# A change to a kernel

A Trainium2 kernel in raw Bass. Each change is traced through the code before it is run; then its result is given, and at the end why.

## The inputs

From the reference program:

~~~python
D_MODEL = 2048
BATCH = 1
SEQ = 512
DEPTH = 1
D_MIX = D_MODEL
NSA_HEADS = 8
NSA_KV_HEADS = 2
NSA_GROUP = NSA_HEADS // NSA_KV_HEADS
NSA_HEAD_DIM = 128
NSA_WIDTH = NSA_HEADS * NSA_HEAD_DIM
NSA_KV_WIDTH = NSA_KV_HEADS * NSA_HEAD_DIM
CMP_BLOCK = 32
CMP_STRIDE = 16
SLC_BLOCK = 64
SLC_TOP_N = 16
WINDOW = 512
SLC_QBLK = 64
WIN_QBLK = 128
RWKV_WIDTH = D_MIX - NSA_WIDTH
RWKV_HEAD_DIM = 64
RWKV_HEADS = RWKV_WIDTH // RWKV_HEAD_DIM
DECAY_LORA = 64
AAA_LORA = 64
SHIFT_COLS = 3 * RWKV_WIDTH + DECAY_LORA + AAA_LORA
NUM_BUCKETS = 32
MAX_DISTANCE = 1024
NORM_EPS = 1e-6
RWKV_GN_EPS = 64e-5
COL_Q = NSA_WIDTH
COL_KV = 6 * NSA_KV_WIDTH
COL_GATE = 3 * NSA_HEADS
COL_ZA = NSA_WIDTH
COL_ZB = RWKV_WIDTH
IN_COLS = COL_Q + COL_KV + COL_GATE + COL_ZA + SHIFT_COLS + COL_ZB
DEPTH_2 = 2
CHUNK = 64
Q_BLOCK = 128
N_MIXERS = 2
EPS = 1e-6
A_HEADS = 16
A_NOPE = 128
A_ROPE = 64
A_QK = A_NOPE + A_ROPE
A_V = 128
A_Q_LORA = 512
A_KV_LORA = 512
A_WIDTH = A_HEADS * A_V
def setup_inputs(seed=0):
    out = dict(first_inputs(seed))
    for name, value in second_inputs(seed + 1).items():
        if name != "x":
            out[name + "_2"] = value
    return out
def setup_inputs(seed=0):
    import zlib
    import numpy as np
    out = dict(_drawn_inputs(seed))
    spreads = {}
    factors = {'cmp_pos_k': 8.0,
     'rwkv_ln_b': 3.672,
     'a_norm_2': 8.0,
     'a_q_norm_2': 8.0,
     'a_kv_norm_2': 8.0,
     'a_q_gain_2': 8.0,
     'a_k_gain_2': 8.0,
     'b_norm_2': 4.89,
     'b_q_gain_2': 8.0,
     'b_k_gain_2': 8.0,
     'b_lambda_q2_2': 36.07,
     'b_lambda_k2_2': 9.693,
     'b_subln_2': 178.058,
     'b_lambda_q1_2': 2.824,
     'b_lambda_k1_2': 5.071}
    for name, (base, spread) in spreads.items():
        noise = np.random.default_rng([zlib.crc32(name.encode()), seed]).standard_normal(out[name].shape)
        drawn = base * np.exp(spread * noise) if base else spread * noise
        out[name] = __import__('jax').numpy.asarray(drawn.astype(out[name].dtype))
    for name, factor in factors.items():
        out[name] = (out[name] * factor).astype(out[name].dtype)
    return out
~~~

## The kernel

This version passes the check below. Parts that the changes do not touch are left out, as marked.

~~~python
from contextlib import ExitStack, contextmanager
import numpy as np
import concourse.bass as bass
from concourse import mybir
F32 = mybir.dt.float32
F32R = mybir.dt.float32r
I32 = mybir.dt.int32
ALU = mybir.AluOpType
ACT = mybir.ActivationFunctionType
AX = mybir.AxisListType.X
P = 128
T = 512
TB = T // P
D = 2048
KT = D // P
# ... lines 16 to 18 left out
NH, NKV, HD = 8, 2, 128
# ... lines 20 to 37 left out
BH = 8
# ... lines 39 to 63 left out
    swap = np.zeros((P, P))
# ... lines 65 to 121 left out
class Kernel:
    def __init__(self, nc, ctx, dram):
# ... lines 124 to 128 left out
        self.XH = self.sb("XH", [P, KT, T], F32R)
        at.append(aligned(nc))
        self.XL = self.sb("XL", [P, KT, T], F32R)
# ... lines 132 to 135 left out
        self.C = self.sb("C", [P, nconst])
# ... lines 137 to 141 left out
        self.PSB = [ctx.enter_context(nc.psum_tensor(f"PS{i}", [P, T], F32)) for i in range(8)]
# ... lines 143 to 195 left out
    def prm(self, name, i=0):
        return self.PRM[:, bass.ds(i + PC[name], 1)]
# ... lines 198 to 266 left out
                    last = nc.tensor.transpose(k.PSB[c % 4][:, b * P:(b + 1) * P], X[:, b, c * P:(c + 1) * P], k.c("ident"))
# ... lines 268 to 270 left out
                last = nc.tensor.transpose(k.PSB[7][:, b * P:(b + 1) * P], rows[:, b, :], k.c("ident"))
# ... lines 272 to 281 left out
def norm(k, n, gain, src=None, dst=0, add=False, ahead=None, prefetch=None):
# ... lines 283 to 285 left out
    SQ = (sq0, sq1)
    bank = k.PSB[6]
    y_in, sq_in, sq_used, st, sr, ri, tn, th, tl, tp = k.norm_sems
# ... lines 289 to 369 left out
        self.raw, self.high, self.low = k.RAWR, k.WHR, k.WLR
        self.s_in = [k.sem(f"{tag}_w_in{j}") for j in range(4)]
        self.s_high, self.s_low, self.s_used = (k.sem(f"{tag}_w_{x}") for x in ("high", "low", "used"))
# ... lines 373 to 375 left out
    def add(self, w, c0, k0, nk, width=P):
# ... lines 377 to 382 left out
    def used(self, eng, n):
        if n in self.by:
            self.by[n](eng)
        else:
            eng.wait_ge(self.s_used, sum(1 for m in range(n + 1) if m not in self.by))
# ... lines 388 to 399 left out
    def split_high(self, act, n):
        if n >= len(self.units):
            return
        act.wait_ge(self.s_in[n % 4], self.units[n][3])
        if n >= 4:
            self.used(act, n - 4)
        self.nc.scalar.activation(self.shaped(self.high, n), self.shaped(self.raw, n), ACT.Copy).then_inc(self.s_high, 1)
    def split_low(self, dve, n):
        if n >= len(self.units):
            return
        dve.wait_ge(self.s_high, n + 1)
        self.nc.vector.tensor_tensor(self.shaped(self.low, n), self.shaped(self.raw, n), f32(self.shaped(self.high, n)), ALU.subtract).then_inc(self.s_low, 1)
    def matmuls(self, pe, n, bank, xh, xl, k0, start, stop, part=None):
# ... lines 413 to 415 left out
        mm = self.nc.tensor.matmul
        out = bank[0:width, :]
        high, low = self.shaped(self.high, n), self.shaped(self.low, n)
# ... lines 419 to 427 left out
        mm = self.nc.tensor.matmul
# ... lines 429 to 442 left out
        mm = self.nc.tensor.matmul
        high, low = self.shaped(self.high, n), self.shaped(self.low, n)
# ... lines 445 to 450 left out
    def tokens(self, pe, n, bank, blocks, xh, xl, k0, start=True, stop=True):
        _, nk, width, _ = self.units[n]
        pe.wait_ge(self.s_low, n + 1)
        mm = self.nc.tensor.matmul
        high, low = self.shaped(self.high, n), self.shaped(self.low, n)
# ... lines 456 to 468 left out
    order = [("cmp", c, c * P) for c in (KC0, KC0 + 1, VC0, VC0 + 1)]
# ... lines 470 to 498 left out
def nsa(k, st, tiles, ntile, res_out):
    nc, d = k.nc, k.d
    B, C = k.PSB, k.c
    room = Room(k, 8 * T)
    E = room.tiles(NH)
    PTS = room.tiles(2 * TB)
    PT = [PTS[:, br * TB:(br + 1) * TB, :] for br in range(2)]
    W1 = PTS.rearrange("p a t -> p (a t)").rearrange("p (l e) -> p l e", e=P)
    VTF = room.take(4 * TB * HD)
    VT = VTF.rearrange("p (r g b d) -> p r g b d", r=2, g=NKV, b=TB)
    FB = VTF[:, 0:T + P]
    KK = room.tiles(4).rearrange("p (r g) t -> p r g t", r=2)
    KV = [room.tiles(3), room.tiles(3)]
    HL, Q = KV[0][:, 0:2, :], KV[1][:, 0:2, :]
    Z, EV, S = room.tiles(2), room.tiles(2), room.tiles(3)
    PTC, TM = room.take(T), room.take(T)
    VC, KCT = room.take(NKV * HD), room.take(NKV * NCMP)
    G = room.take(TB * NGATE).rearrange("p (b n) -> p b n", n=NGATE)
    MX, SIGM, HB, CST = room.take(24), room.take(NKV * NCMP), room.take(NKV * NCMP), room.take(1)
# ... lines 518 to 536 left out
    evac_d, a_sig = k.sem("nsa_evacuated"), k.sem("nsa_sigmoid")
# ... lines 538 to 575 left out
            def store(t):
                sp.wait_ge(evac_d, t + 1)
                j = features.index(t) % 2
                sp.dma_start(k.PROJ[tiles[t][1], :, :], EV[:, j, :]).then_inc(ev_out[j], 16)
# ... lines 580 to 665 left out
                    last = nc.tensor.transpose(B[2 + n % 2][:, tb * P:tb * P + rows], src[0:rows, tb * P:(tb + 1) * P], C("ident")[0:rows, 0:rows])
# ... lines 667 to 686 left out
                    last = nc.tensor.transpose(B[2 + n % 2][0:w, kb * P:(kb + 1) * P], S[:, n % 3, kb * P:kb * P + w], C("ident"))
# ... lines 688 to 755 left out
            def high(h):
                act.wait_ge(s_out, h + 1)
                if h:
                    act.wait_ge(o_spill, 32 * h)
                A(r32(HL[:, 0, :]), TM, ACT.Copy).then_inc(s_xh, 1)
# ... lines 761 to 887 left out
            def output(h):
                dve.wait_ge(s_pv, 3 * h + 3)
                dve.wait_ge(evac_d, where[ZA0 + h] + 1)
                if h:
                    dve.wait_ge(s_xl, h)
                TTn(TM, B[4 + h % 2][:, :], Z[:, h % 2, :], ALU.mult).then_inc(s_out, 1)
# ... lines 894 to 930 left out
        self.order = {e: {n: j + 1 for j, n in enumerate(names)} for e, names in order.items()}
# ... lines 932 to 942 left out
def rwkv(k, st, tiles, first, OU):
# ... lines 944 to 948 left out
    AR = take(2 * T).rearrange("p (j t) -> p j t", t=T)
# ... lines 950 to 959 left out
    DT, RB = L, SQN
    EW, EWI, EWP = (flat[:, n * T:(n + 1) * T] for n in range(3))
    X = take(T).rearrange("p (c f) -> p c f", f=CH)
    SQ = take(T)
# ... lines 964 to 969 left out
    RQ = take(4 * 2 * TB).rearrange("p (n b e) -> p n b e", n=4, e=2)
# ... lines 971 to 974 left out
    C, B = k.c, k.PSB
# ... lines 976 to 984 left out
    S = Marks(k, "rwkvs",
              pool=[f"lot{l}" for l in levels],
              pe=[f"{x}{h}{l}" for l in levels[:-1] for x in "xt" for h in halves] + ["uv"] + [f"{x}{h}{NL - 1}" for x in "xt" for h in halves] + ["pt0", "pt1", "gt0", "h0", "gt1", "h1", "q", "y"] + [f"s{c}" for c in range(1, NCH - 1)] + ["yf"],
              act=[f"xc{h}{l}" for l in levels for h in halves] + ["uvc", "ptc0", "ptc1"],
              dve=[f"ta{h}{l}" for l in levels for h in halves] + ["gti", "hb", "qt"] + [f"su{c}" for c in range(1, NCH - 1)])
# ... lines 990 to 993 left out
    evac_d, a_sig, o_spill, x_back, xa_back = (k.sem("rwkv_" + x) for x in ("evacuated", "sigmoid", "spilled", "x_back", "xa_back"))
# ... lines 995 to 1011 left out
    def blk(b):
        return slice(b * P, (b + 1) * P)
# ... lines 1014 to 1041 left out
            def store(t):
                sp.wait_ge(evac_d, t - first + 1)
                m = (t - first) % 2
                sp.dma_start(k.PROJ[tiles[t][1], :, :], EV[:, m, :]).then_inc(s_store[m], 16)
# ... lines 1046 to 1137 left out
            def key_sums(i):
                N.wait(pe, i, "act.sqk", "act.sga")
                for b in range(TB):
                    last = mm(B[6][:, 2 * b:2 * b + 2], SQN[:, blk(b)], C("cmask"), start=True, stop=True)
                N.did(last, "pe", "ss")
# ... lines 1143 to 1146 left out
                    last = nc.tensor.transpose(B[7][:, blk(b)], RB[:, blk(b)], C("ident"))
# ... lines 1148 to 1253 left out
                    last = nc.tensor.transpose(B[6][:, blk(b)], VB[:, blk(b)], C("ident"))
# ... lines 1255 to 1363 left out
            def root(i):
                N.wait(act, i, "dve.nmax")
                N.did(A(RQ[:, 1, :, :], RQ[:, 0, :, :], ACT.Sqrt), "act", "root")
# ... lines 1367 to 1393 left out
            def out_root(i):
                E.wait(act, i, "dve.ve")
                E.did(A(RQ[:, 3, :, :], RQ[:, 2, :, :], ACT.Sqrt), "act", "vsqrt")
# ... lines 1397 to 1514 left out
            def key_means(i):
                N.wait(dve, i, "pe.ss")
                N.did(TS(RQ[:, 0, :, :], B[6][:, 0:2 * TB].rearrange("p (b e) -> p b e", e=2), 1e-24, None, ALU.max), "dve", "nmax")
            def key_recip(i):
                N.wait(dve, i, "act.root")
                N.did(V.reciprocal(RQ[:, 0, :, :], RQ[:, 1, :, :]), "dve", "nrec")
# ... lines 1521 to 1747 left out
        V = self.k.nc.vector
# ... lines 1749 to 1759 left out
        V, ANG, KF, KI = self.k.nc.vector, self.ANG, self.KF, self.KI
# ... lines 1761 to 1773 left out
        V, ANG, KF = self.k.nc.vector, self.ANG, self.KF
# ... lines 1775 to 1786 left out
def first_out_units(st, w):
    order = [(n, 0) for n in range(4)] + [(n, 1) for n in range(4)] + [(n, h) for n in range(4, KT) for h in range(2)]
    return {(n, h): st.add(w, n * P, 8 * h, 8) for n, h in order}
def mixed_out(k, st, OU, angles):
    nc = k.nc
    Y = k.AR[:, 8 * T:24 * T].rearrange("p (c t) -> p c t", t=T)
    SQ, ACC = k.STG, k.AR[:, 30 * T:31 * T]
# ... lines 1794 to 1853 left out
def latent_units(st, w, wq, wkv, w_out):
    KU, QRU, QNU, VU, OU, AU = {}, {}, {}, {}, {}, {}
# ... lines 1856 to 1860 left out
        OU[n, h] = st.add(w_out, n * P, 8 * (1 - h), 8)
# ... lines 1862 to 1864 left out
    for t in range(2, 25):
        for h in range(2):
            if t == KPE_TILE:
                rope = w[8 * P * h:8 * P * h + 8 * P, 2 * A_LORA:2 * A_LORA + 64]
                AU[t, h] = st.pieces(8, [(rope, 64), (rope, 64)])
            else:
# ... lines 1871 to 1877 stand in the diff
        KU[i] = kv_unit(i, 0)
        VU[i - 1] = kv_unit(i - 1, P)
        QRU[i] = q_unit(i, AV, 64)
        QNU[i] = q_unit(i, 0, AV)
# ... lines 1882 to 1886 left out
def latent(k, st, units, res_out):
    nc, d = k.nc, k.d
    B, C = k.PSB, k.c
# ... lines 1890 to 1900 left out
    KN, QN = ([tiles(2) for _ in halves] for _ in range(2))
    QRG, KR, SQ, SWS = tiles(2), tiles(2), tiles(3), take(T)
    XA, XB = (x[:, 0:8, :] for x in (k.XHF, k.XLF))
    S_ = XA[:, 0:4, :].rearrange("p (j e) t -> p j e t", j=2)
    Z = [XA[:, 4:6, :], XA[:, 6:8, :]]
    PT = XB[:, 0:4, :].rearrange("p a t -> p (a t)").rearrange("p (e b q) -> p e b q", e=2, b=TB)
    VT = XB[:, 4:6, :].rearrange("p a t -> p (a t)").rearrange("p (b n) -> p b n", b=TB)
    HI = XB[:, 6:8, :]
    KPR, RSA = (k.AR[:, n * T:(n + 1) * T] for n in (30, 31))
    RM, RS, RQ = take(24, 1), take(16, 1), [take(8, 1), take(8, 1)]
    MX, GK, KPC = take(12, 1), take(1, 1), take(TB, 1)
    DM, COS, SIN = k.angles()
# ... lines 1913 to 1919 left out
    RT = [COS, SIN] + [DM[:, b, :] for b in range(TB)]
    SQO, ACC = k.STG, KPR
    NHI = [k.XHT[c] for c in range(8)] + [k.XLT[c] for c in range(8)]
    NLO = [k.ARR[:, c, :] for c in range(KT)]
    SB, TBK, OB, FB, MB = B[0:2], B[2:4], B[4], B[5:7], B[7]
    OBK = (MB, FB[0], FB[1])
    AU, KU, QRU, QNU, VU, OU = units
# ... lines 1927 to 1933 left out
    S = Marks(k, "mlas", pe=[f"s{u}" for u in steps], dve=[f"{x}{u}{e}" for u in steps for e in heads for x in "bm"], act=[f"x{u}{e}" for u in steps for e in heads])
    R = Marks(k, "mlat", dve=[f"{x}{u}{e}" for u in steps for e in heads for x in "rp"], pe=[f"t{u}{e}" for u in steps for e in heads], act=[f"c{u}{e}" for u in steps for e in heads])
    for i in range(NP):
        st.by[KU[i]] = lambda eng, i=i: N.wait(eng, i, "pe.k1")
        st.by[QRU[i]] = lambda eng, i=i: N.wait(eng, i, "pe.qr")
        st.by[QNU[i]] = lambda eng, i=i: N.wait(eng, i, "pe.qn1")
        st.by[VU[i]] = lambda eng, i=i: V_.wait(eng, i, "pe.b")
    O = Marks(k, "mlao", pe=["v0", "v1"], dve=["o0", "o1", "lo"], act=["hi"])
    kp_q, kp_s, kp_m, kp_c, gk = (k.sem("kpe_" + x) for x in ("square", "step", "mul", "sums", "gains"))
    a_evac, a_sig, a_sq, a_sum, a_mean, a_root, a_rec, a_norm, a_hi, a_lo = (k.sem("lat_" + x) for x in (
# ... lines 1944 to 1951 left out
    o_spill, x_back = k.sem("mla_out_spilled"), k.sem("mla_x_back")
# ... lines 1953 to 1956 left out
    def blk(b):
        return slice(b * P, (b + 1) * P)
# ... lines 1959 to 1965 left out
    with nc.Block() as block:
# ... lines 1967 to 1997 left out
            def store(n):
                sp.wait_ge(o_evac, n + 1)
                sp.dma_start(k.RESD[n, :, :], RT[n % 6]).then_inc(rt_out[n % 6], 16)
# ... lines 2001 to 2040 left out
        def _(pe):
            mm = nc.tensor.matmul
            ident = C("ident")
            def key(i, e):
                if i:
                    N.wait(pe, i - 1, ("dve.sws", "dve.cq1")[e])
                else:
                    pe.wait_ge(kp_s, 4)
                    pe.wait_ge(a_lo, 8)
                N.did(st.features(pe, KU[i], FB[e][:, :], e * P, CH_, CL, 4), "pe", f"k{e}")
            def sums(src, at, n=1):
                for tb in steps:
                    last = mm(MB[:, at + tb * n:at + (tb + 1) * n], src[:, blk(tb)], C("cmask") if n == 2 else C("ones", 0, 1), start=True, stop=True)
                return last
            def key_sums(i):
                N.wait(pe, i, "act.sk1")
                N.wait(pe, i - 1, "dve.meanq")
                if i == 0:
                    pe.wait_ge(kp_c, 1)
                sums(SQ[:, 0, :], 0)
                N.did(sums(SQ[:, 1, :], TB), "pe", "kn")
            def key_factors(i, e):
                N.wait(pe, i, f"dve.dg{e}")
                if i:
                    V_.wait(pe, i - 1, f"act.{'ab'[e]}")
                N.did(mm(FB[e][:, :], C("ones"), SQ[:, e, :], start=True, stop=True), "pe", f"rk{e}")
            def rotary(i):
                N.wait(pe, i, "dve.kr0")
                N.did(st.features(pe, QRU[i], FB[0][:, :], 0, CH_, CL, 0), "pe", "qr")
            def query(i, e):
                if e:
                    N.wait(pe, i, "dve.cq0")
                else:
                    N.wait(pe, i, "dve.kr1")
                N.did(st.features(pe, QNU[i], FB[1][:, :], e * P, CH_, CL, 0), "pe", f"qn{e}")
            def swap(i):
                N.wait(pe, i, "dve.qg", "act.sqr")
                N.did(mm(FB[0][:, :], C("swap"), QRG[:, i % 2, :], start=True, stop=True), "pe", "sw")
            def rotary_sums(i):
                N.wait(pe, i, "act.sqr")
                N.did(sums(SQ[:, 2, :], 4 * TB, 2), "pe", "qrs")
            def query_sums(i):
                N.wait(pe, i, "act.sq1")
                sums(SQ[:, 0, :], 2 * TB)
                N.did(sums(SQ[:, 1, :], 3 * TB), "pe", "qns")
# ... lines 2086 to 2127 left out
            def out_unit(n, h, part=None):
# ... lines 2129 to 2158 left out
            def mean_square(c):
                pe.wait_ge(a_sq, c + 1)
                mm(SB[c // 4][:, :], C("ones"), SQ[:, c % 3, :], start=(c % 4 == 0), stop=(c % 4 == 3)).then_inc(a_sum, 1)
            def rotary_key():
                pe.wait_ge(kp_q, 1)
                for tb in steps:
                    last = mm(MB[:, tb:tb + 1], SQ[:, 2, blk(tb)], C("cmask", 0, 1), start=True, stop=True)
                last.then_inc(kp_m, 1)
            def rotary_key_swap():
# ... lines 2168 to 2176 stand in the diff
                tile(t)
                for f in after.get(t, ()):
# ... lines 2179 to 2230 left out
        def _(act):
            A = nc.scalar.activation
            def key_square(i, e):
                N.wait(act, i, f"dve.ck{e}")
                N.wait(act, i - 1, "pe.qns")
                N.did(A(SQ[:, e, :], KN[i % 2][:, e, :], ACT.Square), "act", f"sk{e}")
            def rotary_square(i):
                N.wait(act, i, "dve.qg")
                N.wait(act, i - 1, "pe.qrs")
                N.did(A(SQ[:, 2, :], FB[0][:, :], ACT.Square), "act", "sqr")
            def query_square(i, e):
                N.wait(act, i, f"dve.cq{e}", f"pe.rk{e}")
                N.did(A(SQ[:, e, :], QN[i % 2][:, e, :], ACT.Square), "act", f"sq{e}")
            def root(i, x):
                at = 0 if x == "k" else 2 * TB
                N.wait(act, i, "dve.mean" + x)
                N.did(A(RS[:, at:at + 2 * TB], RM[:, at:at + 2 * TB], ACT.Sqrt), "act", "root" + x)
# ... lines 2248 to 2251 left out
            def exps(i, u):
# ... lines 2253 to 2265 left out
            def high(i):
# ... lines 2267 to 2284 left out
            def sigmoid(t):
# ... lines 2286 to 2294 left out
            def rotary_key_square():
                act.wait_ge(a_evac, KPE_TILE + 1)
                act.wait_ge(a_sum, 8)
                A(SQ[:, 2, :], KPR, ACT.Square).then_inc(kp_q, 1)
            def square_and_high(n):
                act.wait_ge(h_add, n + 1)
                A(k.XHT[n], k.RES[:, n, :], ACT.Copy, scale=k.prm("a_norm", n)).then_inc(h_hi, 1)
                if n >= 2:
# ... lines 2303 to 2311 stand in the diff
            for n in range(KT):
                square_and_high(n)
# ... lines 2314 to 2388 left out
        def _(dve):
            V = nc.vector
            TTn, STT, TS = V.tensor_tensor, V.scalar_tensor_tensor, V.tensor_scalar
            def do(name, ins):
                N.did(ins, "dve", name)
            def key_copy(i, e):
                N.wait(dve, i, f"pe.k{e}")
                S.wait(dve, i - 2, "pe.s3")
                do(f"ck{e}", V.tensor_copy(KN[i % 2][:, e, :], FB[e][:, :]))
            def query_copy(i, e):
                N.wait(dve, i, f"pe.qn{e}")
                S.wait(dve, i - 2, "pe.s3")
                do(f"cq{e}", V.tensor_copy(QN[i % 2][:, e, :], FB[1][:, :]))
            def key_means(i):
                N.wait(dve, i, "pe.kn")
                kpc = KPC.unsqueeze(1).broadcast_to([P, 2, TB])
                do("meank", STT(out=RM[:, 0:2 * TB].rearrange("p (e b) -> p e b", e=2), in0=MB[:, 0:2 * TB].rearrange("p (e b) -> p e b", e=2), scalar=1.0 / QK, in1=kpc, op0=ALU.mult, op1=ALU.add))
            def key_diagonals(i):
                N.wait(dve, i, "act.rootk")
                do("reck", V.reciprocal(RS[:, 0:2 * TB], RS[:, 0:2 * TB]))
                N.wait(dve, i, "dve.reck")
                for e in heads:
                    r = RS[:, e * TB:(e + 1) * TB].unsqueeze(2).broadcast_to([P, TB, P])
                    do(f"dg{e}", TTn(SQ[:, e, :].rearrange("p (b t) -> p b t", t=P), C("ident").unsqueeze(1).broadcast_to([P, TB, P]), r, ALU.mult))
            def keys(i):
                for e in heads:
                    N.wait(dve, i, f"pe.rk{e}")
                    x = KN[i % 2][:, e, :]
                    do(f"kg{e}", STT(out=x, in0=x, scalar=GK, in1=FB[e][:, :], op0=ALU.mult, op1=ALU.mult))
                    do(f"kr{e}", TTn(KR[rows(e), i % 2, :], KPR[rows(e), :], FB[e][rows(e), :], ALU.mult))
            def rotary_gain(i):
                N.wait(dve, i, "pe.qr")
                S.wait(dve, i - 2, "pe.s3")
                do("qg", TS(QRG[:, i % 2, :], FB[0][:, :], k.prm("q_gain", 1), None, ALU.mult))
            def rotary_turn(i):
                x = QRG[:, i % 2, :]
                N.wait(dve, i, "pe.sw")
                do("sws", TTn(SWS, FB[0][:, :], SIN, ALU.mult))
                do("qc", TTn(x, x, COS, ALU.mult))
                N.wait(dve, i, "dve.qc")
                do("qa", TTn(x, x, SWS, ALU.add))
# ... lines 2430 to 2452 left out
            def scale(i, u):
# ... lines 2454 to 2460 left out
            def output(i, j):
                O.wait(dve, i, f"pe.v{j}")
                if j == 0:
                    dve.wait_ge(z_in[i % 2], 16 * (i // 2) + 16)
                z = Z[i % 2][:, :, half(j)]
                O.did(TTn(z, OB[:, :].rearrange("p (e q) -> p e q", e=2), z, ALU.mult), "dve", f"o{j}")
# ... lines 2467 to 2475 left out
            def out_evac(n):
                st.used(dve, OU[n, 0])
                dve.wait_ge(rt_in[n % 6], 16 * (n // 6) + 16)
                TTn(RT[n % 6], OBK[n % 3][:, :], RT[n % 6], ALU.add).then_inc(o_evac, 1)
# ... lines 2480 to 2528 left out
            def rotary_key():
                dve.wait_ge(kp_m, 2)
                TS(KPC, MB[:, 0:TB], 1.0 / QK, EPS, ALU.mult, ALU.add).then_inc(kp_c, 1)
                TTn(SWS, FB[0][:, :], SIN, ALU.mult).then_inc(kp_s, 1)
# ... lines 2533 to 2536 left out
                dve.wait_ge(kp_s, 4)
# ... lines 2538 to 2546 stand in the diff
            residual(0)
# ... lines 2548 to 2617 left out
            for n in range(KT):
                for u in range(last, OU[n, 0] + 4):
                    st.split_low(dve, u)
                last = max(last, OU[n, 0] + 4)
                if n:
                    out_low(n - 1)
# ... lines 2624 to 2629 stand in the diff
        for c0 in (BQ0, BK0):
            for c in range(2):
                for half in (0, 8):
                    st.add(w, (c0 + 2 * h + c) * P, half, 8)
        for q in range(4):
            st.add(w, (BV0 + 2 * h) * P, 4 * q, 4, 2 * P)
# ... lines 2636 to 2642 stand in the diff
    B, C = k.PSB, k.c
    HALF = range(2)
    NS = 2 * TB
    XH, XL, ACC = carry
    U0, OU = units
    NPU = 16 * BH
# ... lines 2649 to 2658 left out
    QN, KN = ([tiles(2, 3) for _ in range(2)] for _ in range(2))
    S_ = take(6 * T, 3).rearrange("p (j c t) -> p j c t", c=2, t=T)
    TM = tiles(2, 3)
    DM, PT = tiles(TB), tiles(TB)
    Z = [tiles(2, 1) for _ in HALF]
    VT = [take(2 * T, 1).rearrange("p (b n) -> p b n", b=TB) for _ in HALF]
    SQ, HL = tiles(2, 2), tiles(4, 2)
    RB, RS = ACC, k.AR[:, 31 * T:32 * T]
    o[2], ends[2] = 32 * T, ARENA
    RQM, RQ, MX, LM = take(16, 2), [take(8, 2), take(8, 2)], take(36, 2), take(8, 2)
# ... lines 2669 to 2672 left out
    PI, CI = PT[:, 0, :].bitcast(I32), PT[:, 1, :].bitcast(I32)
    PF, CF, ANG = PT[:, 2, :], PT[:, 3, :], TM[:, 0, :]
    RT = [QN[0][:, 0, :], QN[0][:, 1, :], KN[0][:, 0, :], KN[0][:, 1, :]]
# ... lines 2676 to 2681 stand in the diff
    pos_in, pos_s = s("b_pos_in"), s("b_pos_step")
    p_scores, p_turned, p_values, p_osq, p_qsum, p_ksum, p_rk, p_v, p_lam, p_ot = (s("d_pe_" + x) for x in (
# ... lines 2684 to 2691 stand in the diff
    for p in range(BH):
        st.by[U0 + 16 * p + 11] = lambda eng, p=p: eng.wait_ge(p_v, 2 * p + 2)
    def blk(b):
        return slice(b * P, (b + 1) * P)
    def slope(h):
# ... lines 2697 to 2702 stand in the diff
    with nc.Block() as block:
        @block.sync
        def _(sp):
            pp = d["positions_2"]
            sp.dma_start(PI, pp[0:1, :].broadcast_to([P, T])).then_inc(pos_in, 16)
            with nc.allow_non_contiguous_dma(reason="512 positions, one a partition"):
                sp.dma_start(PQI, pp[0, :].rearrange("(b p) -> p b", p=P)).then_inc(pos_in, 16)
            def spill(b):
                sp.wait_ge(v_lo, 2 * b + 2)
                for x in HALF:
                    sp.dma_start(OUTD[x][2 * b:2 * b + 2, :, :].rearrange("c p t -> p c t"), HL[:, 2 * x:2 * x + 2, :]).then_inc(o_spill, 16)
            for p in range(BH):
                for i in range(16):
# ... lines 2716 to 2724 stand in the diff
            def res_tile(n):
                if n >= 4:
                    sp.wait_ge(v_evac, NPU // 2 + n - 3)
                sp.dma_start(RT[n % 4], k.RESD[n, :, :]).then_inc(rt_in[n % 4], 16)
            def store(n):
                sp.wait_ge(a_oc, n + 1)
                sp.dma_start(d["out"][0, :, n * P:(n + 1) * P].rearrange("(b p) c -> p b c", p=P), OC[n % 2]).then_inc(o_done[n % 2], 16)
            for n in range(4):
                res_tile(n)
# ... lines 2734 to 2744 stand in the diff
        @block.tensor
        def _(pe):
# ... lines 2747 to 2760 left out
            def turned(a, u):
# ... lines 2762 to 2764 left out
                for b in range(TB):
                    last = nc.tensor.transpose(TBK[:, blk(b)], S_[:, nth(a, u) % 3, 0, blk(b)], C("ident"))
                last.then_inc(p_turned, 1)
            def values(b):
                pe.wait_ge(a_pt, TB * b + TB)
                pe.wait_ge(v_evac, evacs(b, 5))
# ... lines 2771 to 2780 stand in the diff
                if b + 1 < BH:
                    pe.wait_ge(a_root, b + 2)
                else:
                    pe.wait_ge(a_oroot, b)
                for j in HALF:
                    last = mm(MB[:, :], C("ones"), TM[:, j, :], start=(j == 0), stop=(j == 1))
                last.then_inc(p_osq, 1)
            def sums(p, n, x0, done):
# ... lines 2789 to 2793 left out
                for c in HALF:
                    for b in range(TB):
                        at = n * NS + c * TB + b
                        last = mm(MB[:, at:at + 1], SQ[:, c, blk(b)], C("ones", 0, 1), start=True, stop=True)
                last.then_inc(done, 1)
            def key_factors(p):
# ... lines 2800 to 2806 stand in the diff
                    if u == 0:
                        pe.wait_ge(v_evac, evacs(p, 2 + c))
                    last = st.tokens(pe, U0 + 16 * p + 8 + u, FB[c], (2 * c, 2 * c + 1), XH, XL, 4 * u, u == 0, u == 3)
# ... lines 2810 to 2813 left out
            def row_norm():
                mm(OB[0][:, :], C("ones"), ACC, start=True, stop=True).then_inc(p_rs, 1)
# ... lines 2816 to 2831 stand in the diff
                    pe.wait_ge(a_oc, n)
                for b in range(TB):
                    last = nc.tensor.transpose(TBK[:, blk(b)], OT[n % 2][:, blk(b)], C("ident"))
                last.then_inc(p_ot, 1)
            row_norm()
            for p in range(BH):
# ... lines 2838 to 2857 left out
                if p == 0:
                    pe.wait_ge(a_lam, 1)
                sums(p, 0, 0, p_qsum)
                value_unit(p, 0)
                value_unit(p, 1)
                if a >= 0:
# ... lines 2864 to 2874 stand in the diff
            a, b = BH - 1, BH - 2
            scores(a, 0)
# ... lines 2877 to 2879 left out
            out_sums(b)
            scores(a, 2)
# ... lines 2882 to 2899 stand in the diff
            Ac = nc.scalar.activation
            def exps(a, u):
                g = nth(a, u)
                for c in HALF:
# ... lines 2904 to 2907 left out
            def copy(a, u):
# ... lines 2909 to 2913 left out
                Ac(PT[:, :, blk(u)], TBK[:, :].rearrange("p (b t) -> p b t", t=P), ACT.Copy).then_inc(a_pt, 1)
            def square(p, i):
                c = i % 2
# ... lines 2917 to 2929 stand in the diff
                    act.wait_ge(v_gate, 2 * p + j - 1)
                Ac(SG[:, j, :], Z[p % 2][:, j, :], ACT.Sigmoid).then_inc(a_sig, 1)
            def out_squares(b):
                for j in HALF:
# ... lines 2934 to 2940 stand in the diff
            def high(b):
                for j in HALF:
                    act.wait_ge(v_oz, 2 * b + j + 1)
                    if b >= BH - 2:
# ... lines 2945 to 3010 left out
            a, b = BH - 1, BH - 2
            sigmoid(a, 1)
            exps(a, 0)
# ... lines 3014 to 3037 stand in the diff
            TTn, STT, TS = V.tensor_tensor, V.scalar_tensor_tensor, V.tensor_scalar
            for j in HALF:
                TTn(LM[:, j:j + 1], k.prm("lam", 2 * j), k.prm("lam", 2 * j + 1), ALU.mult).then_inc(v_lam, 1)
            V.memset(LM[:, 6:7], EPS).then_inc(v_lam, 1)
            TTn(LM[:, 7:8], k.prm("bq_gain"), k.prm("bk_gain"), ALU.mult).then_inc(v_lam, 1)
# ... lines 3043 to 3098 left out
            def bias(a, u):
# ... lines 3100 to 3113 left out
            def difference(a, u):
# ... lines 3115 to 3119 left out
                TTn(MX[:, 24 + j:25 + j], MX[:, 19 + j:20 + j], LM[:, 5:6], ALU.mult).then_inc(v_rec, 1)
                x = S_[:, g % 3, 0, :]
                TS(x, x, MX[:, 18 + j:19 + j], None, ALU.mult).then_inc(v_pa, 1)
                dve.wait_ge(v_rec, 2 * g + 2)
                dve.wait_ge(v_pa, g + 1)
# ... lines 3125 to 3148 stand in the diff
            def low(b):
                for j in HALF:
                    dve.wait_ge(a_hi, 2 * b + j + 1)
                    if b >= BH - 2:
                        TTn(XL[2 * b + j], TM[:, j, :], f32(XH[2 * b + j]), ALU.subtract).then_inc(v_lo, 1)
                    else:
                        TTn(r32(HL[:, 2 + j, :]), TM[:, j, :], HL[:, j, :], ALU.subtract).then_inc(v_lo, 1)
            def out_evac(n):
                st.used(dve, OU[n, 1])
# ... lines 3158 to 3164 stand in the diff
                st.split_low(dve, m)
                if p:
# ... lines 3167 to 3204 left out
                if a >= 0:
                    bias(a, 3)
                factors(p)
# ... lines 3208 to 3215 stand in the diff
            evac(a, 7)
            gate(a, 0)
            bias(a, 0)
# ... lines 3219 to 3244 stand in the diff
        setup(k)
        with k.weights():
            layers(k, dram, stop)
def layers(k, dram, stop):
    st = Stream(k, "w")
# ... lines 3250 to 3252 left out
    last = diff_units(st, dram["b_w_in_2"][0, :, :], dram["b_w_out_2"][0, :, :])
# ... lines 3254 to 3284 left out
~~~

## The check

Each version is built for the chip and then run in the instruction-level simulator with its race detector on. The run must end, and the outputs must be finite and agree with the reference within bounds. A version can fail by a data race, a semaphore race, a deadlock, NaN or inf, wrong values, a read of memory that it has not written, or a refusal by the build. The simulator fills memory that was never written with NaN and refuses most reads of bytes that still belong to an earlier tile. The race detector takes semaphore waits and drains, with what follows from them, as order. Queue order serves between TensorE's matmuls and transposes, except in the row-tile case below; on another engine it does not order a compute instruction's write after an earlier compute instruction's read, whatever the distance. It also counts as data races, when nothing orders them, two engines on one PSUM bank and 32-partition quadrant, reads included; two matmuls from different row tiles of one tiling mode into one bank and quadrant; and two Pool instructions in which different Q7 cores both read or both write the same 16 partitions, the cores being counted from each operand's start partition. A wait on an engine's compute instruction covers its earlier compute instructions. Most reads of SBUF or PSUM bytes last written under another tensor's name are refused, padding included.

## Change 1, to the kernel above

~~~diff
--- before.py
+++ after.py
@@ -1871,7 +1871,7 @@
                 AU[t, h] = st.add(w, t * P if t < KPE_TILE else (t - 1) * P + 64, 8 * h, 8)
         if t == 13:
             KU[0] = kv_unit(0, 0)
-        if t == 14:
+        if t == 15:
             QRU[0] = q_unit(0, AV, 64)
             QNU[0] = q_unit(0, 0, AV)
     for i in range(1, NP):
@@ -2168,9 +2168,9 @@
                 pe.wait_ge(kp_s, 1)
                 mm(FB[0][:, :], C("swap"), KPR, start=True, stop=True).then_inc(kp_m, 1)
             after = {t: [lambda t=t: mean_square(t - 2)] for t in range(2, 10)}
-            after.update({10: [rotary_key], 11: [rotary_key_swap], 13: [lambda: key(0, 0), lambda: key(0, 1), lambda: key_sums(0)],
-                          14: [lambda: key_factors(0, 0), lambda: key_factors(0, 1), lambda: rotary(0), lambda: query(0, 0)],
-                          15: [lambda: swap(0), lambda: rotary_sums(0), lambda: query(0, 1), lambda: query_sums(0)],
+            after.update({10: [rotary_key], 11: [rotary_key_swap], 13: [lambda: key(0, 0), lambda: key(0, 1)], 14: [lambda: key_sums(0)],
+                          15: [lambda: key_factors(0, 0), lambda: key_factors(0, 1), lambda: rotary(0), lambda: query(0, 0)],
+                          16: [lambda: swap(0), lambda: rotary_sums(0), lambda: query(0, 1)], 17: [lambda: query_sums(0)],
                           AT - 1: [lambda: scores(0, 0)]})
             first_tiles()
             for t in range(2, AT):
@@ -2303,9 +2303,9 @@
                     act.wait_ge(h_stat, n - 1)
                 A(GT[:, n % 2, :], k.RES[:, n, :], ACT.Square).then_inc(h_sq, 1)
             after = {6: [lambda: mean_root(0)], 7: [lambda: split_ahead(0)], 10: [rotary_key_square, lambda: mean_root(1)], 11: [lambda: split_ahead(1)],
-                     13: [lambda: key_square(0, 0), lambda: key_square(0, 1), lambda: st.split_high(act, KU[0] + 3), lambda: root(0, "k")],
-                     14: [lambda: st.split_high(act, QRU[0] + 3), lambda: rotary_square(0), lambda: query_square(0, 0), lambda: st.split_high(act, QNU[0] + 3)],
-                     15: [lambda: query_square(0, 1), lambda: root(0, "q")]}
+                     13: [lambda: key_square(0, 0), lambda: key_square(0, 1), lambda: st.split_high(act, KU[0] + 3)], 14: [lambda: root(0, "k")],
+                     15: [lambda: st.split_high(act, QRU[0] + 3), lambda: rotary_square(0), lambda: query_square(0, 0), lambda: st.split_high(act, QNU[0] + 3)],
+                     16: [lambda: query_square(0, 1)], 17: [lambda: root(0, "q")]}
             st.split_high(act, AU[1, 1])
             act.wait_ge(h_mean, 1)
             A(RSB, RSB, ACT.Sqrt).then_inc(h_root, 1)
@@ -2538,9 +2538,9 @@
                 dve.wait_ge(gk, 1)
                 dve.wait_ge(kp_c, 1)
             after = {6: [lambda: normed(0)], 7: [lambda: split_behind(0)], 10: [lambda: normed(1), rotary_key_gain], 11: [lambda: split_behind(1)], 12: [rotary_key],
-                     13: [lambda: key_copy(0, 0), lambda: key_copy(0, 1), lambda: key_means(0), lambda: st.split_low(dve, KU[0] + 3), lambda: key_diagonals(0)],
-                     14: [lambda: keys(0), lambda: st.split_low(dve, QRU[0] + 3), lambda: rotary_gain(0), lambda: query_copy(0, 0), lambda: st.split_low(dve, QNU[0] + 3)],
-                     15: [lambda: rotary_turn(0), lambda: query_copy(0, 1), lambda: query_factors(0)]}
+                     13: [lambda: key_copy(0, 0), lambda: key_copy(0, 1), lambda: st.split_low(dve, KU[0] + 3)], 14: [lambda: key_means(0), lambda: key_diagonals(0)],
+                     15: [lambda: keys(0), lambda: st.split_low(dve, QRU[0] + 3), lambda: rotary_gain(0), lambda: query_copy(0, 0), lambda: st.split_low(dve, QNU[0] + 3)],
+                     16: [lambda: rotary_turn(0), lambda: query_copy(0, 1)], 17: [lambda: query_factors(0)]}
             TTn(GK, k.prm("k_gain", 0), k.prm("q_gain", 0), ALU.mult).then_inc(gk, 1)
             st.split_low(dve, AU[1, 1])
             residual_norm()
@@ -2624,6 +2624,7 @@
                 out_evac(n)
             out_low(KT - 1)
     return NHI, NLO, ACC
+NFIRST = 5
 def diff_units(st, w, w_out):
     U0 = len(st.units)
     for h in range(BH):
@@ -2636,7 +2637,7 @@
         for c in range(2):
             for half in (0, 8):
                 st.add(w, (BG0 + 2 * h + c) * P, half, 8)
-    order = [(0, 0), (1, 0), (0, 1), (1, 1)] + [(n, h) for n in range(2, KT) for h in range(2)]
+    order = [(n, h) for h in range(2) for n in range(NFIRST)] + [(n, h) for n in range(NFIRST, KT) for h in range(2)]
     return U0, {(n, h): st.add(w_out, n * P, 8 * h, 8) for n, h in order}
 def layer3(k, st, units, carry):
     nc, d = k.nc, k.d
@@ -2676,6 +2677,7 @@
     OT = [QN[1][:, 0, :], QN[1][:, 1, :]]
     OC = [KN[1][:, j, :].rearrange("p (b c) -> p b c", c=P) for j in HALF]
     FB, SB, TBK, OB, MB = B[0:2], B[2:4], B[4], B[5:7], B[7]
+    OUB = [*FB, *OB, MB]
     OUTD = [nc.dram_tensor(f"diff_out_{x}", [KT, P, T], F32).ap() for x in ("hi", "lo")]
     BACK = [(k.XH[:, 0:4, :], 0), (k.XH[:, 4:8, :], 1), (k.XL[:, 0:4, :], 2)]
     s = k.sem
@@ -2684,8 +2686,8 @@
         "scores", "turned", "values", "out_sums", "q_sums", "k_sums", "key_factors", "v_tokens", "lambda", "out_turned"))
     v_bias, v_max, v_nmax, v_rec, v_pa, v_prob, v_evac, v_rqr, v_rqx, v_dg, v_key, v_osr, v_o, v_oz, v_lo, v_lam, v_gate, v_rs = (s("d_dve_" + x) for x in (
         "biased", "max", "scaled_max", "recips", "first", "probs", "evacuated", "q_recip", "q_factor", "diag", "keys", "out_recip", "out", "out_gated", "out_low", "lambda", "gated", "norm"))
-    a_exp, a_pt, a_sq, a_root, a_rs, a_sig, a_os, a_oroot, a_hi, a_lam, a_oc = (s("d_act_" + x) for x in (
-        "exps", "pt", "squares", "roots", "norm", "sigmoid", "out_squares", "out_root", "out_high", "lambda", "out_copied"))
+    a_kroot, a_exp, a_pt, a_sq, a_root, a_rs, a_sig, a_os, a_oroot, a_hi, a_lam, a_oc = (s("d_act_" + x) for x in (
+        "key_roots", "exps", "pt", "squares", "roots", "norm", "sigmoid", "out_squares", "out_root", "out_high", "lambda", "out_copied"))
     o_spill, x_back, rt_in = s("d_out_spilled"), [s(f"d_x_back{j}") for j in range(3)], [s(f"d_res_in{j}") for j in range(4)]
     o_done = [s(f"d_out_stored{j}") for j in HALF]
     p_rs = s("d_pe_norm")
@@ -2697,6 +2699,8 @@
         return float(2.0 ** -((h + 1) * 8.0 / BH))
     def nth(a, u):
         return a * TB + u
+    def ob(b):
+        return OB if b + 1 < BH else SB
     def evacs(p, i):
         return 8 * p + i + 1
     NPOS = 6 + 5 * TB
@@ -2716,9 +2720,9 @@
                     st.load(sp, U0 + 16 * p + i + 4)
                 if p >= 2:
                     spill(p - 2)
-            st.used(sp, U0 + NPU - 1)
             sp.wait_ge(o_spill, 32 * (BH - 2))
             for hi, g in BACK:
+                st.used(sp, U0 + NPU - (1 if g == 2 else 2))
                 lo = f32(k.ARR[:, 4 * g:4 * g + 4, :])
                 for x, X in enumerate((f32(hi), lo)):
                     sp.dma_start(X, OUTD[x][4 * g:4 * g + 4, :, :].rearrange("c p t -> p c t")).then_inc(x_back[g], 16)
@@ -2734,11 +2738,11 @@
             for n in range(KT):
                 st.load(sp, U0 + NPU + 2 * n + 4)
                 st.load(sp, U0 + NPU + 2 * n + 5)
-                if n >= 2:
-                    store(n - 2)
-                    if n + 2 < KT:
-                        res_tile(n + 2)
-            for n in (KT - 2, KT - 1):
+                if n >= 2 and n + 2 < KT:
+                    res_tile(n + 2)
+                if n >= 3:
+                    store(n - 3)
+            for n in range(KT - 3, KT):
                 store(n)
             for j in HALF:
                 sp.wait_ge(o_done[j], 16 * (KT // 2))
@@ -2771,10 +2775,10 @@
                 if b + 1 < BH:
                     pe.wait_ge(v_key, 2 * b + 4)
                 else:
-                    pe.wait_ge(v_o, 2 * b)
+                    pe.wait_ge(v_bias, NS * BH)
                 for j in HALF:
                     for x in range(TB):
-                        last = mm(OB[j][:, :], VT[b % 2][:, x, blk(j)], PT[:, x, :], start=(x == 0), stop=(x == TB - 1))
+                        last = mm(ob(b)[j][:, :], VT[b % 2][:, x, blk(j)], PT[:, x, :], start=(x == 0), stop=(x == TB - 1))
                     last.then_inc(p_values, 1)
             def out_sums(b):
                 pe.wait_ge(a_os, 2 * b + 2)
@@ -2800,7 +2804,7 @@
                 if p >= 2:
                     pe.wait_ge(v_o, 2 * (p - 1))
                 for c in HALF:
-                    pe.wait_ge(v_dg, 2 * p + c + 1)
+                    pe.wait_ge(a_sq, 4 * p + 2 + c + 1)
                     mm(OB[c][:, :], C("ones"), SQ[:, c, :], start=True, stop=True).then_inc(p_rk, 1)
             def value_unit(p, u):
                 for c in HALF:
@@ -2816,16 +2820,23 @@
                 for b in range(TB):
                     last = mm(OB[1][:, b:b + 1], ACC[:, blk(b)], C("ones", 0, 1), start=True, stop=True)
                 last.then_inc(p_rs, 1)
-            def out_unit(n, h):
-                if h == 0:
-                    pe.wait_ge(v_evac, NPU // 2 + n - 1)
+            def out_unit(n, h, part=None):
+                if h == 0 and part != 1:
                     if n < 2:
-                        for g in HALF:
-                            pe.wait_ge(x_back[g], 32)
-                elif n == 0:
+                        pe.wait_ge(x_back[0], 32)
+                        pe.wait_ge(v_evac, NPU // 2 + n - 1)
+                    elif n < 4:
+                        pe.wait_ge(v_o, 2 * (BH - 1))
+                    elif n == 4:
+                        pe.wait_ge(a_oroot, BH)
+                    else:
+                        pe.wait_ge(v_evac, NPU // 2 + n - NFIRST + 1)
+                if h == 0 and n == 0 and part == 1:
+                    pe.wait_ge(x_back[1], 32)
+                if h == 1 and n == 0:
                     pe.wait_ge(x_back[2], 32)
                     pe.wait_ge(v_lo, 2 * BH)
-                st.matmuls(pe, OU[n, h], FB[n % 2], XH, XL, 8 * h, h == 0, h == 1)
+                st.matmuls(pe, OU[n, h], OUB[n % NFIRST], XH, XL, 8 * h, h == 0, h == 1, part)
             def out_turned(n):
                 pe.wait_ge(v_evac, NPU // 2 + n + 1)
                 if n >= 1:
@@ -2864,11 +2875,10 @@
                     turned(a, 2)
                 value_unit(p, 2)
                 value_unit(p, 3)
-                sums(p, 1, 0, p_ksum)
                 if a >= 0:
                     scores(a, 3)
+                key_factors(p)
                 tile(p, 6)
-                key_factors(p)
                 tile(p, 7)
                 if a >= 0:
                     turned(a, 3)
@@ -2882,18 +2892,21 @@
             turned(a, 1)
             scores(a, 3)
             turned(a, 2)
-            out_unit(0, 0)
+            out_unit(0, 0, 0)
             turned(a, 3)
-            out_unit(1, 0)
+            out_unit(1, 0, 0)
             values(a)
+            out_unit(0, 0, 1)
             out_sums(a)
-            out_unit(0, 1)
-            out_unit(1, 1)
-            out_turned(0)
-            for n in range(2, KT):
-                for h in HALF:
-                    out_unit(n, h)
-                out_turned(n - 1)
+            out_unit(1, 0, 1)
+            for n in range(2, NFIRST):
+                out_unit(n, 0)
+            for n in range(KT):
+                if n >= NFIRST:
+                    out_unit(n, 0)
+                out_unit(n, 1)
+                if n:
+                    out_turned(n - 1)
             out_turned(KT - 1)
         @block.scalar
         def _(act):
@@ -2917,13 +2930,18 @@
                 act.wait_ge(v_evac, evacs(p, i))
                 if i < 2:
                     if p:
-                        act.wait_ge(p_rk, 2 * (p - 1) + c + 1)
+                        act.wait_ge(v_key, 2 * (p - 1) + c + 1)
                 else:
                     act.wait_ge(p_qsum, p + 1)
                 Ac(SQ[:, c, :], (QN, KN)[i // 2][p % 2][:, c, :], ACT.Square).then_inc(a_sq, 1)
             def root(p):
-                act.wait_ge(p_ksum, p + 1)
-                Ac(RQM, MB[:, 0:2 * NS], ACT.Sqrt, scale=1.0 / HD, bias=LM[:, 6:7]).then_inc(a_root, 1)
+                act.wait_ge(p_qsum, p + 1)
+                if p:
+                    act.wait_ge(v_rqx, p)
+                Ac(RQM[:, 0:NS], MB[:, 0:NS], ACT.Sqrt, scale=1.0 / HD, bias=LM[:, 6:7]).then_inc(a_root, 1)
+                for c in HALF:
+                    act.wait_ge(p_rk, 2 * p + c + 1)
+                    Ac(SQ[:, c, :], OB[c][:, :], ACT.Sqrt, scale=1.0 / HD, bias=LM[:, 6:7]).then_inc(a_kroot, 1)
             def sigmoid(p, j):
                 act.wait_ge(v_evac, evacs(p, 6 + j))
                 if p:
@@ -2934,7 +2952,7 @@
                     act.wait_ge(p_values, 2 * b + j + 1)
                     if b:
                         act.wait_ge(v_lo, 2 * b)
-                    Ac(TM[:, j, :], OB[j][:, :], ACT.Square).then_inc(a_os, 1)
+                    Ac(TM[:, j, :], ob(b)[j][:, :], ACT.Square).then_inc(a_os, 1)
             def out_root(b):
                 act.wait_ge(p_osq, b + 1)
                 Ac(RS, MB[:, :], ACT.Sqrt, scale=1.0 / (2 * HD), bias=LM[:, 6:7]).then_inc(a_oroot, 1)
@@ -3014,24 +3032,30 @@
             out_squares(b)
             exps(a, 1)
             copy(a, 0)
-            out_root(b)
             exps(a, 2)
             copy(a, 1)
-            high(b)
             exps(a, 3)
             copy(a, 2)
-            st.split_high(act, U0 + NPU + 3)
+            out_root(b)
             copy(a, 3)
-            st.split_high(act, U0 + NPU + 4)
+            m = U0 + NPU
+            st.split_high(act, m + 3)
+            high(b)
             out_squares(a)
+            st.split_high(act, m + 4)
             out_root(a)
+            for u in (5, 6):
+                st.split_high(act, m + u)
             high(a)
-            st.split_high(act, U0 + NPU + 5)
-            st.split_high(act, U0 + NPU + 6)
+            for u in (7, 8, 9, 10):
+                st.split_high(act, m + u)
             for n in range(KT):
-                st.split_high(act, U0 + NPU + 2 * n + 7)
+                if n and n < NFIRST - 1:
+                    st.split_high(act, m + NFIRST + 5 + n)
+                elif n >= NFIRST - 1:
+                    for u in HALF:
+                        st.split_high(act, m + 2 * n + 6 + u)
                 out_copy(n)
-                st.split_high(act, U0 + NPU + 2 * n + 8)
         @block.vector
         def _(dve):
             V = nc.vector
@@ -3125,24 +3149,24 @@
                 STT(out=x, in0=S_[:, g % 3, 1, :], scalar=MX[:, 24 + j:25 + j], in1=x, op0=ALU.mult, op1=ALU.add).then_inc(v_prob, 1)
             def factors(p):
                 dve.wait_ge(a_root, p + 1)
-                V.reciprocal(RQM, RQM).then_inc(v_rqr, 1)
+                V.reciprocal(RQM[:, 0:NS], RQM[:, 0:NS]).then_inc(v_rqr, 1)
                 dve.wait_ge(v_rqr, p + 1)
                 TS(RQ[p % 2], RQM[:, 0:NS], HD ** -0.5 / slope(p), None, ALU.mult).then_inc(v_rqx, 1)
-                for c in HALF:
-                    r = RQM[:, NS + c * TB:NS + (c + 1) * TB].unsqueeze(2).broadcast_to([P, TB, P])
-                    TTn(SQ[:, c, :].rearrange("p (b t) -> p b t", t=P), C("ident").unsqueeze(1).broadcast_to([P, TB, P]), r, ALU.mult).then_inc(v_dg, 1)
+            def key_recip(p, c):
+                dve.wait_ge(a_kroot, 2 * p + c + 1)
+                V.reciprocal(SQ[:, c, :], SQ[:, c, :]).then_inc(v_dg, 1)
             def keys(p):
                 for c in HALF:
-                    dve.wait_ge(p_rk, 2 * p + c + 1)
+                    dve.wait_ge(v_dg, 2 * p + c + 1)
                     x = KN[p % 2][:, c, :]
-                    STT(out=x, in0=x, scalar=LM[:, 7:8], in1=OB[c][:, :], op0=ALU.mult, op1=ALU.mult).then_inc(v_key, 1)
+                    STT(out=x, in0=x, scalar=LM[:, 7:8], in1=SQ[:, c, :], op0=ALU.mult, op1=ALU.mult).then_inc(v_key, 1)
             def output(b):
                 dve.wait_ge(a_oroot, b + 1)
                 V.reciprocal(RS, RS).then_inc(v_osr, 1)
                 dve.wait_ge(v_osr, b + 1)
                 dve.wait_ge(v_gate, 2 * b + 2)
                 for j in HALF:
-                    STT(out=TM[:, j, :], in0=OB[j][:, :], scalar=k.prm("subln", j), in1=RS, op0=ALU.mult, op1=ALU.mult).then_inc(v_o, 1)
+                    STT(out=TM[:, j, :], in0=ob(b)[j][:, :], scalar=k.prm("subln", j), in1=RS, op0=ALU.mult, op1=ALU.mult).then_inc(v_o, 1)
                 for j in HALF:
                     dve.wait_ge(v_o, 2 * b + j + 1)
                     STT(out=TM[:, j, :], in0=TM[:, j, :], scalar=1.0 - LAM_INIT, in1=Z[b % 2][:, j, :], op0=ALU.mult, op1=ALU.mult).then_inc(v_oz, 1)
@@ -3158,7 +3182,7 @@
                 dve.wait_ge(rt_in[n % 4], 16 * (n // 4) + 16)
                 if n >= 2:
                     dve.wait_ge(p_ot, n - 1)
-                TTn(OT[n % 2], FB[n % 2][:, :], RT[n % 4], ALU.add).then_inc(v_evac, 1)
+                TTn(OT[n % 2], OUB[n % NFIRST][:, :], RT[n % 4], ALU.add).then_inc(v_evac, 1)
             row_norm()
             for p in range(BH):
                 a, b, m = p - 1, p - 2, U0 + 16 * p + 3
@@ -3208,8 +3232,10 @@
                 if a >= 0:
                     difference(a, 3)
                 st.split_low(dve, m + 13)
+                key_recip(p, 0)
                 st.split_low(dve, m + 14)
                 evac(p, 6)
+                key_recip(p, 1)
                 keys(p)
                 st.split_low(dve, m + 15)
             a, b = BH - 1, BH - 2
@@ -3219,26 +3245,27 @@
             difference(a, 0)
             gate(a, 1)
             bias(a, 1)
-            output(b)
             difference(a, 1)
             bias(a, 2)
+            bias(a, 3)
+            difference(a, 2)
+            difference(a, 3)
+            m = U0 + NPU
+            st.split_low(dve, m + 3)
+            output(b)
             low(b)
-            difference(a, 2)
-            bias(a, 3)
-            difference(a, 3)
-            st.split_low(dve, U0 + NPU + 3)
-            st.split_low(dve, U0 + NPU + 4)
+            for u in (4, 5):
+                st.split_low(dve, m + u)
             output(a)
+            st.split_low(dve, m + 6)
             low(a)
-            st.split_low(dve, U0 + NPU + 5)
-            st.split_low(dve, U0 + NPU + 6)
-            for n in HALF:
+            for u in (7, 8):
+                st.split_low(dve, m + u)
+            for n in range(KT):
+                if n >= NFIRST:
+                    st.split_low(dve, m + 2 * n + 4)
                 out_evac(n)
-                st.split_low(dve, U0 + NPU + n + 7)
-            for n in range(2, KT):
-                st.split_low(dve, U0 + NPU + 2 * n + 5)
-                out_evac(n)
-                st.split_low(dve, U0 + NPU + 2 * n + 6)
+                st.split_low(dve, m + (NFIRST + 4 + n if n < NFIRST else 2 * n + 5))
 def build(nc, dram, stop=None):
     with ExitStack() as ctx:
         k = Kernel(nc, ctx, dram)
~~~

### Trace

1. The hunks in order.
 - Latent: `QRU[0]`/`QNU[0]` move from after tile 14 to after tile 15. The PE, ACT and DVE `after` tables spread the pair-0 work over tiles 13 to 17.
 - `diff_units`: the output order becomes (0..4, 0), (0..4, 1), then pairs from n=5.
 - layer3: `OUB = [*FB, *OB, MB]` (banks 0, 1, 5, 6, 7), semaphore `a_kroot`, and `ob(b)`, which gives SB (banks 2, 3) for b=7.
 - sync: the x_back gates become per group; the `res_tile`/`store` order changes.
 - PE: `values`, `key_factors`, `out_unit` and the tail. The call `sums(p, 1, ...)` is removed.
 - ACT: `square`, `root`, `out_squares` and the tail.
 - DVE: `factors`, `key_recip`, `keys`, `output`, `out_evac` and the tail.

2. Latent tables. The units become AU..13, KU0 (4), AU14, AU15, QRU0, QNU0, AU16. PE runs key(0,·) after 13, then rotary and query after 15, with query(0,1) after 16. QNU0's slot is released by "pe.qn1", now after tile 16. Before, qn1 came after tile 15 while QNU was placed after 14, so the distance is the same.

3. Latent cross-engine order. PE after 14 runs key_sums, which needs sk1 (ACT after 13). DVE after 14 runs key_means (needs kn), then key_diagonals (needs rootk, ACT after 14, needs meank). PE after 15 runs key_factors, needing dg. DVE `keys` needs rk; rotary writes FB[0] after kr0; qg after qr; query(0,0) after kr1. ACT rotary_square needs qg. PE after 16: swap needs qg and sqr, query(0,1) needs cq0. PE query_sums after 17 needs sq1 (ACT after 16, needs cq1, DVE after 16). ACT root q after 17 needs meanq, from query_factors (DVE after 17). Each wait points to an equal or earlier slot. `scores(0,0)` stays at AT-1, and tiles run to 24, so it is later than 17. Closed.

4. Output unit order. With m=U0+NPU: (n,0)=m+n for n<5, (n,1)=m+5+n, then (n,0)=m+2n, (n,1)=m+2n+1 for n≥5. The DVE tail splits m+3, 4, 5, 6, 7, 8; then n=0..4 gives m+9..m+13. At n=5: m+14 before the evac and m+15 after. At n=15 it gives m+34 and m+35, dropped by the length guard. Continuous. ACT: m+3..m+10, n=0 none, n=1..3 give m+11..m+13, n=4 gives m+14, 15, n=5 gives 16, 17. Continuous.

5. Does the tail splitting deadlock? `split_high(u)` needs unit u-4 used. m+7 needs m+3 = (3,0), whose PE wait is `v_o >= 14`, an earlier DVE output(6). m+8 needs (4,0), unit m+4, only for split m+8: the wait there is a_oroot ≥ 8, given by ACT out_root(7) before high(7). m+9 needs (0,1), which waits v_lo ≥ 16, that is DVE low(7), after ACT high(7) and split_low(m+6). Split m+6 needs m+2 used: `v_o >= 14`, met. ACT splits m+5 and m+6 before high(7): m+5 needs (1,0) complete, which PE runs after out_sums(7). out_sums(7) waits a_os ≥ 16, done before in ACT. The osq wait for b=7 is a_oroot ≥ 7, met. m+10 needs (1,1) at m+6. PE's loop is (0,1), (1,1), out_turned(0), (2,1). m+10 needs only (1,1), so ACT reaches n=0 afterwards. Copy 0 needs out_turned(0), which needs v_evac for n=0.

6. DVE evac(0): splits m+7 and m+8 precede it, from ACT. `st.used(OU[0,1])`, then m+9 (high done), evac(1), m+10, evac(2), which waits p_ot ≥ 1, then m+11 (ACT n=1, after copy(0)). ACT m+11 needs m+7=(2,1): PE runs it after out_turned(1)? The loop gives n=1: (1,1), turned(0); n=2: (2,1), turned(1). Copy(1) then needs turned(1). No cycle. For n=5, PE `out_unit(5,0)` waits NPU//2+5-5+1, evac(0), the same bank 0. It needs low m+10, made after evac(1). PE turned(3) has run. Evac(4) waits p_ot ≥ 3. Good. PE at n=5 (5,1) needs low m+11 after evac(2). Evac(5) needs m+14 low: ACT at n=4, before copy(4). m+14 needs m+10 used, which is (5,0). PE reaches (5,0) after turned(3), fine; ACT's copy(3) needs turned(3). m+15 needs (5,1)=m+11, run after (5,0) before turned(4). Fine.

7. Sync. x_back g=0 and 1 wait for U0+NPU-2 used; g=2 waits for NPU-1. Do the targets stay in use by weights? BACK writes k.XH[0:8] and k.XL[0:4], the hi parts, and k.ARR tiles 0..11 for the low parts. The carry is XH=NHI and XL=NLO; NHI is XHT/XLT tiles, NLO is ARR[0..15]. Unit NPU-1 is the last gate unit (c=1, half=8) and reads XH tiles 8..15 (k.XL[0:8]) and ARR 8..15. Unit NPU-2 (half=0) reads 0..7. Groups 0 and 1 touch tiles 0..7 only, so NPU-2 being used suffices, and g=2 touches 8..11 after NPU-1. The per-unit tile order is consistent with `8*h`. Earlier units finish before NPU-2 on the PE queue. Closed.

8. sync tail loads. Load m+2n+4 and +5 come before res_tile and store. n=2 does res_tile(4), waiting v_evac for n=0; n=3 does res_tile(5) (evac 1) and store(0), which waits a_oc ≥ 1. Does a load wait hold it? `load(u)` waits for raw slot release, presumably low(u-4) done; at n=2 the loads are m+8 and m+9, needing m+5. At n=3 loads m+10, 11 need m+7, before evac(0). But res_tile(4) precedes them and waits v_evac(0): evac(0) is preceded by low m+8, loaded at n=2. After evac(0), m+9 is loaded. Loads m+10, m+11 come after evac(0). ACT splits m+10 before copy(0), satisfied once sync passes. At n=3 res_tile(5) waits evac(1): needs m+9 low, met. n=4: loads m+12, 13 need m+8, 9; store(0) at n=3 waits copy(0), whose turned(0) needs evac(0). Res_tile(6) at n=4 waits evac(2). Evac(2) needs m+10 low, loaded, and p_ot 1. Store(1) waits copy(1): ACT split m+11 then copy(1), loaded. n=5: loads 14, 15; res 7 waits evac(3): needs m+11, m+12 lows, loaded at n=3 and n=4; m+12's high on ACT at n=2. Store(2): ACT split m+12, then copy(2), fine. n=6: loads 16, 17, res 8 waits evac(4), needing m+12 low. Store(3) needs copy(3) after split m+13. n=7: loads 18, 19, res 9 waits evac(5): needs m+14 low, loaded. Store(4): ACT n=4 splits m+14, 15. Good. n=8: res 10 waits evac(6): m+15, m+16; store(5): splits m+16, 17, loaded at n=6. Steady.

9. OC reuse: ACT copy(n) waits for store(n-2) in left-out lines, o_done. ACT copy(2) needs store(0), issued at n=3 after res_tile(5), evac(1), independent. Copy(3) needs store(1), issued at n=4 after res(6). Copy(4) needs store(2), n=5 after evac(3): evac(3) waits p_ot ≥ 2, fine.

10. Banks for the tail. values(7) writes SB banks 2, 3, waiting v_bias ≥ `NS * BH`=64. v_bias increments: the name NS is 2*TB=8, and bias runs 4 per head over 2 components, 64 if each of c increments. DVE reads of the SB scores finish with the biases. Does anything else read SB? exps work on S_ after bias. Closed. out_unit(0,0,0) writes bank 0 after x_back[0] and evac(NPU//2-1): NPU//2=64, so v_evac ≥ 63 for n=0 and ≥ 64 for n=1. evac alternates FB by i%2: index 62 is bank 0, 63 bank 1. Good. Bank 5 at n=2 and bank 6 at n=3: previous readers are output(6) (v_o 14) and out_squares(6), earlier than osr. key_factors(7) readers finished before values(6). Bank 7 at n=4: readers are out_root(7), a_oroot 8. Earlier root reads precede that on ACT. row_norm's OB use is early.

11. `part` in matmuls: out_unit(0,0,0) runs the first half with XH 0..3 (x_back[0]), and part 1 4..7. For n=1 part 0 needs only x_back[0]; its part 1 is queued after n=0's x_back[1] wait. For part=0, does matmuls wait s_low and for part=1 increment s_used? Left out, but latent's `out_unit(n, h, part=None)` uses the same argument. Interleaving part 0 of two units before part 1 leaves the used increments in unit order. Accumulation groups lie in separate banks.

12. Does (0,0,0) block values(7) in a cycle? x_back[0] needs o_spill ≥ 32*6=192, spill(5). Spill(5) is in the p=7 loop. No cycle.

13. Key factors. PE waits a_sq ≥ 4p+2+c+1: the squares of head p in order q0, q1, k0, k1. mm ones·SQ gives column sums broadcast over partitions. ACT root writes SQ[:,c] from OB[c] after p_rk, same-slot reader being that matmul. DVE takes the reciprocal after a_kroot, v_dg; keys waits v_dg. v_dg ≥ 2p+c+1 closes the RAW. Next square(p+1, 0) waits v_key ≥ 2p+c+1. Closed. OB[c] is then overwritten by values(b=p-1), waiting `v_key >= 2b+4`=2p+2, and v_key follows ACT's read. Conversely key_factors(p) writes OB after v_o of values(p-2): `v_o >= 2(p-1)` for p≥2. Is OB also read by ACT out_squares(p-2)? It precedes output through oroot.

14. PE order: key_factors(p) sits after scores(a,3), before tile(p,6). It needs square(p,3), which needs evac(p,3) and p_qsum. v_o ≥ 2(p-1), output(p-2), is in left-out DVE lines. ACT root in the p loop sits in left-out lines; previously it waited p_ksum, after value units 2, 3. DVE factors(p) comes after bias(a,3) and now needs only the query root. The new key root on ACT waits p_rk, which requires v_o(p-2). If output(p-2) on DVE came after factors(p), would a cycle occur? Factors needs only the first activation; key_recip comes after difference(a,3). ACT order matters: exps(a,3) against root(p). difference(a,3) needs exps(a,3); if root(p) precedes it, root needs p_rk, needing scores(a,3), which needs bias(a,2) read: met. Closed on the printed lines.

15. MB: the q sums write MB[:, 0:8]; ACT root reads it. PE osq(b) with b+1<BH waits a_root ≥ b+2, the query root of p=b+1. Its count is one per p. For p+1, q sums must follow MB's reader out_root(p-1); that wait lies in left-out lines of `sums`. RQM is rewritten at root(p) after v_rqx ≥ p, the reader of the former value.

16. p_ksum is no longer incremented. Is it waited anywhere else? The printed waits are only the removed one. `sums` has left-out waits; its signature still takes `done`. A wait there like `a_sq >= 4*p+2*n+2` with n=0 works. A wait for the prior MB reader, `a_root`, is unchanged in count.

17. Output tail order on TM. output(6) on DVE is delayed after difference(7,3); TM is written by output(6) and by out_squares(7) after `v_lo >= 14`, low(6). ACT high(6) precedes out_squares(7); v_lo(14) needs high. Low(6) comes after output(6) on DVE. PE osq(6) is in out_sums(6), before scores(7,2); ACT out_root(6) after copy(7,2). PE turned(7,3) needs TBK copied by copy(7,2): no root needed. DVE split m+3 needs high m+3, which ACT issues after out_root(6) and copy(7,3); copy(7,3) needs turned(7,3), preceded by out_unit(0,0,0). Split_high(m+3) needs NPU-1 used, met. Then output(6), then high(6), low(6). high(6) writes XH tiles 12, 13 (b≥BH-2), last read by gate units, used; ARR 12, 13 likewise. ACT split m+4 after out_squares(7), needs (0,0) used, in other words part 1 after values(7). values(7) waits copy(7,3) and v_bias. Met. DVE m+4, 5 before output(7); m+5 needs (1,0) used, after out_sums(7). No cycle.

18. PSUM neighbours: DVE reads SB in output(7) while PE writes banks 5, 6, 7; distinct. OT/OC sit in QN[1]/KN[1], and RT in QN[0]/KN[0]: head 7 uses index 1. OT[0] is written by evac(0), after scores(7) complete. RB/RS untouched. out_squares(7) reading SB waits p_values. PT for values(7) is unchanged.

19. Forecast weighing. The riskiest new access is SQ being reused in place for the key root, closed by p_rk, a_kroot, v_dg and v_key in sequence. Next is values(7) into banks 2 and 3, closed by v_bias ≥ 64. The residual doubt is the left-out ACT loop order around root(p). No fault follows from the printed lines, so a pass is expected.

Verdict before the run: it passes the check (chance of passing: 77 in 100).

### Result

The version passed the check. It also gave the right result on a Trainium2 chip.

## Why change 1 passed

A near version failed with a data race:

~~~text
PsumBankConflict: PSUM bank conflict (core 0): DVE READ(PS0) and the earlier PE WRITE(PS0) both use PSUM bank 0, partitions 0-31, and nothing orders them: the earlier instruction is PE instruction #16376 and engine DVE is only synchronized with PE instructions through #16371.
Prior Instruction I-28133 :  PE Matmult wait:S[w_w_low]>=409 out=[dt.float32@PS0_set:[[512, 128], [1, 512]]] in=[dt.float32r@XH_set:[[8192, 128], [1, 512]], dt.float32r@WHT1_set:[[4096, 128], [1, 128]]] start_tensor_calc=True stop_tensor_calc=False tile_size=(128, 128) tile_position=(0, 0) 
[cut]
~~~

From that version to this one:

~~~diff
--- before.py
+++ after.py
@@ -3183,5 +3183,5 @@
                 if n >= 2:
                     dve.wait_ge(p_ot, n - 1)
-                TTn(OT[n % 2], FB[n % 2][:, :], RT[n % 4], ALU.add).then_inc(v_evac, 1)
+                TTn(OT[n % 2], OUB[n % NFIRST][:, :], RT[n % 4], ALU.add).then_inc(v_evac, 1)
             row_norm()
             for p in range(BH):
~~~

The easiest place to break was the pairing of output writer and reader. `out_unit` now writes `OUB[n % NFIRST]`, with `OUB = [*FB, *OB, MB]`, so outputs 0 to 4 sit in banks 0, 1, 5, 6 and 7. Output 5 returns to bank 0. `out_evac` reads the same `OUB[n % NFIRST]`, so evac(0) is bank 0's only reader between outputs 0 and 5, and `pe.wait_ge(v_evac, NPU // 2 + n - NFIRST + 1)` makes (5,0) wait for it at 65.

The near version read `FB[n % 2]`. Its evac(2) and evac(4) would also read PS0. PE runs `out_turned(3)` before (5,0), and that waits for evac(3), which covers evac(2) but not evac(4). evac(4) waits for unit (4,1) and for `p_ot` 3, neither of which covers (5,0). The likely pair is therefore evac(4) against the first matmul of (5,0). The message fits: the write has `start_tensor_calc=True`, and #16376 is five after #16371, which matches the end of (4,1) followed by the four transposes of `out_turned(3)`.

The deciding rule is the check's own: two engines on one PSUM bank and quadrant must be ordered. The Trainium skill's PSUM page says that such an overlap raises `PSUM_COLLISION`. The near version's values, and its behaviour on a chip, are not run.

The trace in hindsight. The forecast was right. Step 6 comes nearest to the cause: "evac(0), the same bank 0" ties the wait of (5,0) to the right reader.

Step 8 is false in "evac(3): needs m+11, m+12 lows". In the DVE loop `out_evac(n)` precedes the split of m+9+n for n below 5, so evac(3) needs m+11 only, and m+12 follows it.

Steps 8, 9, 10, 11, 14, 15 and 16 rested partly on left-out lines: the load gate, the `OC` waits, the bias count, `part`, the ACT loop order and the waits in `sums`. The pass settles that these led to no reported race or deadlock.

To carry over. When a change rotates matmul outputs over more PSUM banks, check for every output index that the evacuation reads the writer's bank, and that the bank's next writer waits for the last evacuation that reads it.
